# A change to a kernel

A Trainium2 kernel in raw Bass. Each change is traced through the code before it is run; then its result is given, and at the end why.

## The inputs

From the reference program:

~~~python
D_MODEL = 1024
BATCH = 1
SEQ = 512
DEPTH = 1
N_MEM = 256
CONV_CH = D_MODEL
CONV_WIDTH = 31
N_HEADS = 8
HEAD_DIM = D_MODEL // N_HEADS
ATTN_W = N_HEADS * HEAD_DIM
IDX_HEADS = 8
IDX_DIM = 64
TOPK_MAX = 256
Q_BLOCK = 128
X_HEADS = 4
X_HEAD_DIM = 128
X_W = X_HEADS * X_HEAD_DIM
D_FF = 4 * D_MODEL
EPS = 1e-6
IN_SIZES = (CONV_CH, CONV_CH, ATTN_W, ATTN_W, ATTN_W, IDX_HEADS * IDX_DIM, IDX_DIM, IDX_HEADS, D_MODEL, D_MODEL)
IN_WIDTH = sum(IN_SIZES)
ML_HEADS = 4
ML_QK = 64
ML_V = 128
ML_CONV = 4
ML_CHUNK = 64
MLA_HEADS = 8
MLA_NOPE = 64
MLA_ROPE = 32
MLA_V = 64
MLA_Q_RANK = 256
MLA_KV_RANK = 128
ROPE_THETA = 10000.0
D_FF_2 = 4 * D_MODEL
ML_WIDTH = ML_HEADS * ML_V
MLA_WIDTH = MLA_HEADS * MLA_V
MIX_WIDTH = ML_WIDTH + MLA_WIDTH
QK_COLS = 2 * ML_HEADS * ML_QK
GATE_COLS = 2 * ML_HEADS
IN_WIDTH_2 = QK_COLS + 2 * ML_WIDTH + GATE_COLS + MLA_Q_RANK + MLA_KV_RANK + MLA_ROPE
_drawn_inputs = setup_inputs
def setup_inputs(seed=0):
    out = dict(first_inputs(seed))
    for name, value in second_inputs(seed + 1).items():
        if name != "x":
            out[name + "_2"] = value
    return out
def setup_inputs(seed=0):
    import zlib
    import numpy as np
    out = dict(_drawn_inputs(seed))
    spreads = {}
    factors = {'norm_mix_g': 3.359,
     'b_gate': 8.0,
     'conv_ln_g': 5.128,
     'conv_ln_b': 5.342,
     'norm_x_g': 8.0,
     'norm_mem_g': 8.0,
     'conv_b_2': 15.195,
     'q_norm_2': 7.379,
     'kv_norm_2': 2.695,
     'norm_ffn_g': 4.187,
     'ml_head_norm_2': 7.511}
    for name, (base, spread) in spreads.items():
        noise = np.random.default_rng([zlib.crc32(name.encode()), seed]).standard_normal(out[name].shape)
        drawn = base * np.exp(spread * noise) if base else spread * noise
        out[name] = jnp.asarray(drawn.astype(out[name].dtype))
    for name, factor in factors.items():
        out[name] = (out[name] * factor).astype(out[name].dtype)
    return out
~~~

## The kernel

This version passes the check below. Parts that the changes do not touch are left out, as marked.

~~~python
from contextlib import ExitStack
import numpy as np
import concourse.bass as bass
from concourse import mybir
ALU = mybir.AluOpType
ACT = mybir.ActivationFunctionType
AX = mybir.AxisListType
F32 = mybir.dt.float32
F32R = mybir.dt.float32r
I32 = mybir.dt.int32
P = 128
D = 1024
KB = D // P
T = 512
# ... lines 15 to 20 left out
HEADS = 8
# ... lines 22 to 24 left out
XH = 4
ML_HEADS = 4
ML_QK = 64
ML_V = 128
ML_TAPS = 4
MLA_HEADS = 8
NOPE = 64
ROPE = 32
MLA_V = 64
FF_GROUPS = 4
RING = 4
# ... lines 36 to 41 left out
STAGES = [("MK", 4), ("MV", 4), ("QI", 4), ("KI", 1), ("C", 16), ("G", 16), ("V", 8), ("ATT", 16),
          ("CO", 8), ("AO", 8), ("MX", 8), ("QX", 4), ("OX", 4), ("FF1", 64), ("CQ", 2), ("CKV", 1),
          ("KR", 1), ("QK", 4), ("UQ", 2), ("UKV", 1), ("OA", 1), ("VM", 4), ("OM", 3), ("WO", 8), ("FF2", 64)]
CH = {}
_n = 0
for _name, _count in STAGES:
    CH[_name] = _n
    _n += _count
CHUNKS = _n
OUTS = [("MK", 4), ("MV", 2), ("QI", 4), ("KI", 1), ("C", 16), ("G", 16), ("V", 8), ("ATT", 16),
        ("CO", 8), ("AO", 8), ("MX", 8), ("QX", 4), ("OX", 8), ("FF1", 64), ("CQ", 2), ("CKV", 1),
        ("KR", 1), ("QK", 4), ("UQ", 8), ("UKV", 8), ("OA", 1), ("VM", 4), ("OM", 3), ("WO", 8), ("FF2", 64)]
# ... lines 54 to 70 left out
CONSTS = [("ident", P), ("ones", P), ("bias", T), ("maskT", P), ("misc", 8)]
CON = {}
_n = 0
for _name, _count in CONSTS:
    CON[_name] = _n
    _n += _count
NCONST = _n
EPS_COL, INV_COL, SIGN_COL, ONE_COL = 0, 1, 2, 3
TWO_PI = float(2 * np.pi)
PI_SAFE = float(np.nextafter(np.float32(np.pi), np.float32(0)))
PI_HI = 6.28125
PI_MID = float(np.float32(np.floor((TWO_PI - PI_HI) * 2.0 ** 21) / 2.0 ** 21))
PI_LO = float(np.float32(TWO_PI - PI_HI - PI_MID))
ROUND = 12582912.0
SEMAPHORES = """
angles centred cn_hi_done cn_ready cn_scaled conv_done convact_ready cq_squared f_hi f_ready f_sq
floors_done gains_ready gate_step gated gates_done gates_turned gcols_done hg_hi hg_ready ki_split
kr_moved kv_keys_done kv_odd kv_values_done late_landed ln_added ln_hi ln_inv ln_root ln_scaled ln_silu ln_squared
# ... lines 89 to 95 stand in the diff
uq_out vm_rows wi_copied wi_turned x2_done x2_gained y_pool y_scaled y_written rows_done
"""
CO_BESIDE = 3
ML_EVERY, ML_START = 7, 3
ML_END = ML_EVERY * (ML_HEADS - 1) + ML_START + 13
BESIDE = [3, 3, 2, 4, 4, 4, 4, 3, 3, 2, 0, 2, 2, 2, 1, 1, 2, 1, 2, 1, 1, 1, 2, 1, 2, 1, 1, 1]
BESIDE_DONE = {2: 0, 4: 1, 6: 2, 9: 3, 15: 4, 21: 5, 27: 6}
BESIDE_BANK = 7
CONV_AT = {0: 0, 1: 2, 5: 1, 8: 3}
SILU_AT = {4: (0, 2), 10: (1, 3)}
KEYS_AT = {0: (1,), 4: (2, 3), 8: (4, 5), 10: (6, 7)}
GATES_AT = 1
LN_MEAN_AT, LN_VAR_AT, LN_SCALE_AT, LN_SILU_AT, LN_SPLIT_AT = 4, 9, 12, 16, 17
MEM_SCALE_AT = 26
def program(nc, stream, xT, memT, cols_in, consts_in, pos_in, out):
    with ExitStack() as ctx:
        def sem(name):
            return ctx.enter_context(nc.semaphore(name))
        def at(name, shape, offset, dt=F32):
            return nc.alloc_sbuf_tensor_at(name, shape, dt, offset=offset)
        W0, A0, B0, C0 = 2048, 34816, 67584, 101376
        G0, H0, QK0, BIAS0, KX0, TMP0, CON0 = 134144, 166912, 183296, 191488, 199680, 207872, 220160
# ... lines 118 to 128 left out
        gate_c = at("gate_c", [P, KB, T], G0)
        gate_a = at("gate_a", [P, KB, T], G0 + 16384)
# ... lines 131 to 153 left out
        gcols = at("gcols", [P, 2, TB, ML_HEADS], small0 + 2528)
        fcols = at("fcols", [P, TB, ML_HEADS], small0 + 2656)
# ... lines 156 to 158 left out
        mem_raw = at("mem_raw", [P, KB, M], G0)
        mem_sq = at("mem_sq", [P, KB, M], G0 + 8192)
        mem_hi = at("mem_hi", [P, KB, M], G0 + 16384, F32R)
        mem_lo = at("mem_lo", [P, KB, M], G0 + 24576, F32R)
# ... lines 163 to 170 left out
        ln_rstd = at("ln_rstd", [P, T], small0 + 480)
        ln_sq = at("ln_sq", [P, KB, T], B0)
        qxT = at("qxT", [P, XH, T], G0)
        xo_hi = at("xo_hi", [P, XH, T], C0, F32R)
        xo_lo = at("xo_lo", [P, XH, T], C0 + 16384, F32R)
        ff_t = at("ff_t", [P, 2, T], TMP0)
        ff_f = at("ff_f", [P, 2, T], TMP0 + 4096)
        ssq_g = at("ssq_g", [P, T], TMP0 + 8192)
        sq_g = at("sq_g", [P, T], TMP0 + 10240)
        cq_sq = at("cq_sq", [P, 3, T], TMP0)
        cq_rstd = at("cq_rstd", [P, 2, T], TMP0 + 6144)
        cq = at("cq", [P, 3, T], C0)
        cn_hi = at("cn_hi", [P, 3, T], TMP0, F32R)
        cn_lo = at("cn_lo", [P, 3, T], C0 + 24576, F32R)
# ... lines 185 to 190 stand in the diff
        kh = at("kh", [P, MLA_HEADS, T], C0)
        gt = at("gt", [P, 6, T], B0)
        ropet = at("ropet", [P, 2, T], G0 + 24640)
        angle = at("angle", [P, 2, T], G0)
        rot = at("rot", [P, 2, T], B0 + 22528)
        krT = at("krT", [P, T], B0 + 26624)
        posi = at("posi", [P, T], G0 + 4096, I32)
        qrot = at("qrot", [P, 2, T], B0 + 28672)
        sT = at("sT", [P, 2, T], TMP0)
        decay = at("decay", [P, 2, T], B0 + 12288)
        negm_diag = at("negm_diag", [P, TB, P], B0 + 16384)
        mrow = at("mrow", [P, T], B0 + 18432)
        ml_square = at("ml_square", [P, T], B0 + 20480)
        ml_spread = at("ml_spread", [P, TB, P], C0 + 24576)
# ... lines 205 to 207 left out
        for k, hi, lo in ((4, B0 + 28672, B0 + 30720), (0, B0 + 2048, B0 + 4096), (5, C0 + 26624, C0 + 28672),
                          (6, C0 + 30720, B0 + 10240), (1, G0 + 28736, B0 + 26624)):
# ... lines 210 to 213 left out
        y_out = at("y_out", [P, KB, T], G0)
# ... lines 215 to 218 left out
        ident = con("ident", P)
# ... lines 220 to 225 left out
        w_lo_done = sem("w_lo_done")
# ... lines 227 to 234 left out
        sems = {n: sem(n) for n in SEMAPHORES.split()}
# ... lines 236 to 238 left out
        DSA_G, X_G, MLA_G = 0, HEADS, HEADS + XH
        def keys_of(G, qb):
            return M if X_G <= G < MLA_G else (qb + 1) * P
        def scale_of(G):
            if G < MLA_G:
                return float(P) ** -0.5
            return float(NOPE + ROPE) ** -0.5
        def bias_of(G, qb):
# ... lines 247 to 249 left out
            if G < X_G or G >= MLA_G:
                return con("bias", n, T - n)
            return con("bias", n, 0)
        def out_of(G):
            if G < X_G:
                return ps[2][:, :], c_hi[:, G, :], c_lo[:, G, :]
            if G < MLA_G:
                return ps[2][:, :], xo_hi[:, G - X_G, :], xo_lo[:, G - X_G, :]
            h = G - MLA_G
            r = slice(MLA_V * (h % 2), MLA_V * (h % 2) + MLA_V)
            return ps[2][r, :], mix_hi[ML_HEADS + h // 2][r, :], mix_lo[ML_HEADS + h // 2][r, :]
        def turned_bank(U):
            return ps[6 + U % 2] if U < 4 * MLA_G else ps[6]
# ... lines 263 to 265 left out
        def _(sp):
# ... lines 267 to 271 left out
            with sp.Fori(1, CHUNKS // RING) as i:
# ... lines 273 to 275 left out
                                 stream[bass.ds(RING * i + j, 1), :, :].rearrange("o p n -> (o p) n")
                                 ).then_inc(raw_landed[j], 16)
            for i in range(KB):
                if i in POOL_ADDS:
                    sp.wait_ge(sems["y_pool"], POOL_ADDS.index(i) + 1)
                else:
                    sp.wait_ge(sems["y_written"], len([j for j in range(i + 1) if j not in POOL_ADDS]))
                sp.dma_start(out[:, i, :], y_out[:, i, :]).then_inc(out_landed, 16)
            sp.wait_ge(out_landed, 16 * KB)
        @block.gpsimd
        def _(pool):
            nc.gpsimd.memset(conv_in[:, :, 0:PAD], 0.0).then_inc(sems["pad_zeroed"], 1)
            def remainder(c, j):
                pool.wait_ge(w_hi_done, c + 1)
                nc.gpsimd.tensor_tensor(w_lo[:, j, :], w_raw[:, j, :], w_hi[:, j, :].bitcast(F32),
# ... lines 291 to 299 stand in the diff
            for j in range(KB):
                nc.gpsimd.tensor_tensor(res[:, j, :], res[:, j, :], col("norm_final_g", j).to_broadcast([P, T]),
                                        ALU.mult).then_inc(sems["x2_gained"], 1)
            for j in range(KB):
                pool.wait_ge(sems["x2_gained"], j + 1)
                nc.gpsimd.tensor_tensor(res[:, j, :], res[:, j, :], rstd[:, :], ALU.mult).then_inc(sems["x2_done"], 1)
            def ml_lo(h):
                pool.wait_ge(sems["ml_hi"], h + 1)
                if h == 1:
                    pool.wait_ge(sems["rope_done"], MLA_HEADS)
                nc.gpsimd.tensor_tensor(mix_lo[h], hml[:, h % 2, :], mix_hi[h].bitcast(F32), ALU.subtract
                                        ).then_inc(sems["ml_ready"], 1)
            for c in range(CH["OM"], CH["WO"] + 1):
                remainder(c, c % RING)
            for h in range(ML_HEADS):
                ml_lo(h)
                if h < RING - 1:
                    remainder(CH["WO"] + 1 + h, 1 + h)
            with pool.Fori(mix + 1, last) as i:
                for j in range(RING):
                    remainder(RING * i + j, j)
            for j in range(AHEAD):
                remainder(CH["FF2"] + j, j)
            for j in range(1, KB):
                pool.wait_ge(sems["post_scaled"], j + 1)
                pool.wait_ge(sems["x2_done"], KB)
                nc.gpsimd.tensor_tensor(res[:, j, :], res[:, j, :], mixed[:, j, :], ALU.add
                                        ).then_inc(sems["post_added"], 1)
            remainder(CH["FF2"] + AHEAD, AHEAD)
            with pool.Fori(last + 1, CHUNKS // RING) as i:
                for j in range(RING):
                    remainder(RING * i + j, j)
# ... lines 332 to 336 left out
        def _(pe):
            def mm(o, l, r, start=True, stop=True):
                return nc.tensor.matmul(o, l, r, start=start, stop=stop)
            def three(o, wh, wl, xh, xl, start, stop):
                mm(o, wh, xh, start, False)
                mm(o, wh, xl, False, False)
                return mm(o, wl, xh, False, stop)
# ... lines 344 to 348 left out
            def chunk(c, slot, o, bank, hi, lo, width=T, ready=None, base=0, first=None, ks=range(KB)):
                if ks[0] == 0:
                    pe.wait_ge(w_lo_done, c + 1)
# ... lines 352 to 360 left out
            def stage(name, n, hi, lo, width=T, ready=None, base=0):
# ... lines 362 to 367 left out
                with pe.Fori(0, n // RING) as i:
# ... lines 369 to 371 left out
            def token_major(c0, o0, blocks, hi, lo, ready=None, base=0, beside=None):
                for t in range(RING):
# ... lines 374 to 376 left out
                    pe.wait_ge(w_lo_done, c0 + t + 1)
                    for b in range(blocks):
                        if t == 0:
                            bank_free(o0 + b)
                        for kk in range(2):
# ... lines 382 to 387 left out
                            mm(o, xh, wh, k == 0, False)
                            mm(o, xh, wl, False, False)
                            m = mm(o, xl, wh, False, k == KB - 1)
# ... lines 391 to 393 left out
            def stat(n, bank, parts, width=T):
                for k, (s, v, part) in enumerate(parts):
                    if s is not None:
                        pe.wait_ge(s, v)
                    m = mm(ps[bank][:, 0:width], ones, part, k == 0, k == len(parts) - 1)
                m.then_inc(sems["stat_ready"], 1)
            def token_scales(squares, src, n, part=None, last=None):
                if part in (None, 0):
# ... lines 402 to 404 left out
                    for tb in range(TB):
                        b = slice(tb * P, (tb + 1) * P)
                        m = mm(ps[STAT][:, tb:tb + 1], src[:, b], ones[:, 0:1], True, last is None)
                        if last is not None:
                            m = mm(ps[STAT][:, tb:tb + 1], last[1][:, b], ones[:, 0:1], False, True)
                    m.then_inc(sems["stat_ready"], 1)
                if part in (None, 1):
                    pe.wait_ge(sems["spread_done"], n)
                    for tb in range(TB):
                        m = mm(ps[5][:, tb * P:(tb + 1) * P], ones, spread[:, tb, :])
                    m.then_inc(sems["scales_ready"], 1)
            def attend(G0, n_heads, score, value, hook=None):
                n_units = 4 * n_heads
                def scores(n):
                    U, G, qb = 4 * G0 + n, G0 + n // 4, n % 4
                    if U >= 2:
                        pe.wait_ge(sems["p_ready"], U - 1)
                    score(G, qb, ps[4 + U % 2][:, 0:keys_of(G, qb)]).then_inc(sems["s_ready"], 1)
                def turn(n):
                    U, G, qb = 4 * G0 + n, G0 + n // 4, n % 4
                    pe.wait_ge(sems["p_scaled"], U + 1)
                    if U >= 2:
                        pe.wait_ge(sems["pT_copied"], U - 1 if U < 4 * MLA_G else U)
                    for kb in range(keys_of(G, qb) // P):
                        r = slice(kb * P, (kb + 1) * P)
                        m = nc.tensor.transpose(turned_bank(U)[:, r], probs[:, U % 2, r], ident)
                    m.then_inc(sems["pT_ready"], 1)
                def values_out(n):
                    U, G, qb = 4 * G0 + n, G0 + n // 4, n % 4
# ... lines 434 to 437 left out
                    for kb in range(nk):
                        m = mm(out_of(G)[0][:, qb * P:(qb + 1) * P], value(G, kb),
                               probsT[:, U % 2, kb * P:(kb + 1) * P], kb == 0, kb == nk - 1)
                    m.then_inc(sems["pv_done"], 1)
# ... lines 442 to 458 left out
            pe.wait_ge(sems["qi_split"], 2)
            stage("KI", 1, a_hi, a_lo)
            pe.wait_ge(sems["mem_added"], 3)
            mm(ps[4][:, 0:M], ones, mem_sq[:, 0, :])
            for b in range(MB):
                m = mm(ps[4][:, M + b:M + b + 1], mem_sq[:, 0, b * P:(b + 1) * P], ones[:, 0:1])
# ... lines 465 to 467 left out
            for tb in range(TB):
                m = nc.tensor.transpose(ps[5][:, tb * IDX_HEADS:(tb + 1) * IDX_HEADS],
                                        wi_rows[0:IDX_HEADS, tb * P:(tb + 1) * P],
                                        ident[0:IDX_HEADS, 0:IDX_HEADS])
            m.then_inc(sems["wi_turned"], 1)
            for n in range(3 * IDX_HEADS):
                qb, h = 1 + n // IDX_HEADS, n % IDX_HEADS
                r = slice(IDX_DIM * (h % 2), IDX_DIM * (h % 2) + IDX_DIM)
                if n >= 2:
                    pe.wait_ge(sems["relu_ready"], n - 1)
                o, keys, b = ps[6 + n % 2][:, 0:(qb + 1) * P], slice(0, (qb + 1) * P), slice(qb * P, (qb + 1) * P)
                if n == 0:
                    pe.wait_ge(sems["qi_split"], IDX_HEADS)
                    pe.wait_ge(sems["ki_split"], 2)
                mm(o, qi_parts[:, h, b], ki_hi[:, keys], True, False)
                mm(o, qi_parts[r, h, b], ki_lo[r, keys], False, True).then_inc(sems["logits_ready"], 1)
# ... lines 484 to 499 left out
            def dsa_score(G, qb, o):
                pe.wait_ge(evac_act, O["ATT"] + 2 * G + 2)
                return mm(o, qT[:, G % 2, qb * P:(qb + 1) * P], kT[:, G % 2, 0:(qb + 1) * P])
            def dsa_hook(n):
# ... lines 504 to 510 left out
                if n in (LN_MEAN_AT, LN_VAR_AT):
                    pe.wait_ge(sems["ln_added"], (KB - 1) * (1 if n == LN_MEAN_AT else 2))
                    mm(ps[3][:, :], ones, ln_rstd[:, :]).then_inc(sems["ln_sum"], 1)
# ... lines 514 to 537 left out
            def x_score(G, qb, o):
# ... lines 539 to 542 left out
                return mm(o, qxT[:, h, qb * P:(qb + 1) * P], kxT[:, h, :])
            attend(X_G, XH, x_score, lambda G, kb: vx[:, kb, (G - X_G) * P:(G - X_G + 1) * P], x_hook)
            for j in range(XH):
                c = CH["OX"] + j
                pe.wait_ge(w_lo_done, c + 1)
# ... lines 548 to 559 left out
            def feed_forward(name, s, hset, norm):
# ... lines 561 to 570 left out
                with pe.Fori(1, FF_GROUPS) as g:
# ... lines 572 to 577 left out
            stage("CQ", 2, a_hi, a_lo, ready=sems["hg_ready"], base=2 * KB)
# ... lines 579 to 583 left out
            for tb in range(TB):
                m = nc.tensor.transpose(ps[6][:, tb * P:(tb + 1) * P], ssq[:, tb * P:(tb + 1) * P], ident)
# ... lines 586 to 592 left out
            for t in range(2):
                c = CH["UQ"] + t
                pe.wait_ge(w_lo_done, c + 1)
                for j in range(4):
                    o = O["UQ"] + 4 * t + j
                    bank_free(o)
                    for k in range(2):
                        if t == 0 and j == 0:
                            pe.wait_ge(sems["cn_ready"], k + 1)
# ... lines 602 to 608 left out
            pe.wait_ge(w_lo_done, c + 1)
            pe.wait_ge(sems["cn_ready"], 3)
# ... lines 611 to 623 left out
            chunk(CH["OA"], CH["OA"] % RING, O["OA"], O["OA"] % RING, a_hi, a_lo)
            def turn_gates():
                pe.wait_ge(evac_dve, O["VM"] - DVE_FROM)
                pe.wait_ge(sems["gates_done"], 1)
                for tb in range(TB):
                    for i, row in enumerate((0, 3)):
                        c = (i * TB + tb) * ML_HEADS
                        m = nc.tensor.transpose(ps[3][:, c:c + ML_HEADS], gt[0:ML_HEADS, row, tb * P:(tb + 1) * P],
                                                ident[0:ML_HEADS, 0:ML_HEADS])
                m.then_inc(sems["gates_turned"], 1)
            def values_step(tb, k):
                c, o = CH["VM"] + k // 2, O["VM"] + tb
                if tb == 0 and k % 2 == 0:
                    pe.wait_ge(w_lo_done, c + 1)
# ... lines 638 to 642 left out
                mm(bank, xh, wh, k == 0, False)
                mm(bank, xh, wl, False, False)
                m = mm(bank, xl, wh, False, k == KB - 1)
                if tb == TB - 1 and k % 2 == 1:
                    m.then_inc(chunk_done, 1)
                elif k == KB - 1:
                    m.then_inc(sems["vm_rows"], 1)
            def gate_step(j, k):
                c, o = CH["OM"] + j, O["OM"] + j
                if k == 0:
                    pe.wait_ge(evac_dve, o - DVE_FROM)
                chunk(c, c % RING, None, BESIDE_BANK, a_hi, a_lo, ks=range(k, k + 1))
            def beside(n):
                for u in range(sum(BESIDE[:n]), sum(BESIDE[:n + 1])):
                    if u < TB * KB:
                        values_step(u // KB, u % KB)
                    else:
                        gate_step(u // KB - TB, u % KB)
            pe.wait_ge(evac_dve, O["OA"] - DVE_FROM)
# ... lines 662 to 684 stand in the diff
                    pe.wait_ge(sems["ml_sT"], u + 1)
                    if h == 0:
                        pe.wait_ge(evac_dve, O["VM"] + jb + 1 - DVE_FROM)
                    if jb == 0 and h >= 1:
                        pe.wait_ge(sems["ml_num"], h)
                        pe.wait_ge(sems["ml_gated"], h)
                    part = sT[:, u % 2, 0:T - jb * P]
                    mm(num[:, jb * P:T], v_ml[:, jb, h * ML_V:(h + 1) * ML_V], part, jb == 0, jb == TB - 1)
                    for qb in range(jb, TB):
                        m = mm(dn[:, qb:qb + 1], part[:, (qb - jb) * P:(qb - jb + 1) * P], ones[:, 0:1],
                               jb == 0 and qb == 0, jb == TB - 1)
                    m.then_inc(sems["ml_out"], 1)
                if st == 8:
                    pe.wait_ge(sems["ml_sq"], h + 1)
                    pe.wait_ge(sems["ml_den"], h + 1)
                    for tb in range(TB):
                        m = mm(dn[:, TB + tb:TB + tb + 1], ml_square[:, tb * P:(tb + 1) * P], ones[:, 0:1])
                    m.then_inc(sems["ml_sum"], 1)
                if st == 10:
                    pe.wait_ge(sems["ml_spread"], h + 1)
                    for tb in range(TB):
                        m = mm(dn[:, tb * P:(tb + 1) * P], ones, ml_spread[:, tb, :])
                    m.then_inc(sems["ml_scale"], 1)
            def ml_hook(n):
                if n == GATES_AT:
                    turn_gates()
                beside(n)
                for h in range(ML_HEADS):
                    ml_step(h, n - ML_START - ML_EVERY * h)
            def mla_score(G, qb, o):
                h = G - MLA_G
# ... lines 716 to 722 stand in the diff
            def wo_step(j, i):
                c, o, k = CH["WO"] + j, O["WO"] + j, order[i]
                if i == 0:
                    pe.wait_ge(w_lo_done, c + 1)
                    if j == 0:
                        pe.wait_ge(evac_dve, O["WO"] - DVE_FROM)
                    elif j == 1:
                        pe.wait_ge(sems["pT_copied"], 4 * (MLA_G + MLA_HEADS))
                    else:
                        bank_free(o)
                if j == 0 and k < ML_HEADS:
                    pe.wait_ge(sems["ml_ready"], k + 1)
                elif j == 0:
                    pe.wait_ge(sems["o_ready"], MLA_G + 2 * (k - ML_HEADS) + 2)
# ... lines 737 to 749 left out
            def norm_pre_mlp(k):
                pe.wait_ge(sems["res_sq"], 4 * KB + k + 1)
                mm(ps[STAT][:, :], ones, sq[:, k % 2, :], k == 0, k == KB - 1).then_inc(sems["post_summed"], 1)
# ... lines 753 to 756 left out
        def _(act):
# ... lines 758 to 775 left out
            def empty(c, o, dst, rows=slice(0, P), width=T, row_block=None):
# ... lines 777 to 781 left out
            def attend(G0, n_heads, hook=None, after=None):
                n_units = 4 * n_heads
                def exps(n):
                    U, G, qb = 4 * G0 + n, G0 + n // 4, n % 4
# ... lines 786 to 788 left out
                    r = slice(0, keys_of(G, qb))
                    A.activation(probs[:, U % 2, r], ps[4 + U % 2][:, r], ACT.Exp, bias=negmax[:, U % 2:U % 2 + 1],
                                 scale=-1.0, accum_out=rowsum[:, U % 2:U % 2 + 1]).then_inc(sems["p_ready"], 1)
                def turned(n):
                    U, G, qb = 4 * G0 + n, G0 + n // 4, n % 4
                    act.wait_ge(sems["pT_ready"], U + 1)
                    if U >= 2:
                        act.wait_ge(sems["pv_done"], U - 1)
                    r = slice(0, keys_of(G, qb))
                    A.copy(probsT[:, U % 2, r], turned_bank(U)[:, r]).then_inc(sems["pT_copied"], 1)
                def out_hi(G):
                    o, hi, _ = out_of(G)
                    act.wait_ge(sems["pv_done"], 4 * (G + 1))
                    if G == MLA_G + MLA_HEADS - 2:
# ... lines 803 to 806 left out
                for n in range(n_units):
# ... lines 808 to 812 left out
                    if n % 4 == 0 and n >= 4:
                        out_hi(G0 + n // 4 - 1)
                    if after is not None:
                        after(n)
                out_hi(G0 + n_heads - 1)
# ... lines 818 to 846 left out
            low, high = slice(0, IDX_DIM), slice(IDX_DIM, 2 * IDX_DIM)
# ... lines 848 to 895 left out
            def dsa_hook(n):
# ... lines 897 to 911 left out
                if n == LN_SILU_AT:
                    for k in range(KB):
                        act.wait_ge(sems["ln_scaled"], k + 1)
                        A.activation(conv_io[:, k, :], conv_io[:, k, :], ACT.Silu, bias=col("conv_ln_b", k)
# ... lines 916 to 923 left out
            act.wait_ge(sems["pv_done"], 4 * X_G)
# ... lines 925 to 931 left out
            def residual(e, hset, i, gain, dst_hi, done, src=None, gain_g=None):
# ... lines 933 to 936 left out
                if e == 4 and i >= 2:
                    act.wait_ge(sems["post_summed"], i - 1)
                elif e == 5 and i < 2:
                    act.wait_ge(sems["post_summed"], KB - 1 + i)
# ... lines 941 to 983 left out
            def feed_forward(name, s, last, beside=None):
                ff_group(name, s, 0, beside=beside)
                with act.Fori(1, FF_GROUPS - 1) as g:
# ... lines 987 to 989 left out
            act.wait_ge(sems["pv_done"], 4 * MLA_G)
            act.dma_start(posi[:, :], pos_in.to_broadcast([P, T])).then_inc(sems["late_landed"], 16)
            rr = slice(NOPE, NOPE + ROPE)
# ... lines 993 to 1000 left out
            round_to(CH["CQ"])
            root(4, rstd[:, :], STAT, 1.0 / D)
            round_to(CH["CQ"] + 1)
# ... lines 1004 to 1006 left out
            for i in range(3):
                act.wait_ge(evac_dve, O["CQ"] + i + 1 - DVE_FROM)
                A.activation(cq_sq[:, i, :], cq[:, i, :], ACT.Square).then_inc(sems["cq_squared"], 1)
                round_to(CH["CQ"] + 1 + i)
            act.wait_ge(evac_dve, O["KR"] + 1 - DVE_FROM)
            g4 = slice(0, ML_HEADS)
            A.activation(gt[g4, 0, :], krT[g4, :], ACT.Identity, bias=col("b_gates_2", 0, p1=ML_HEADS)
                         ).then_inc(sems["gate_step"], 1)
            A.copy(gt[g4, 1, :], krT[32:32 + ML_HEADS, :]).then_inc(sems["gate_step"], 1)
            act.wait_ge(sems["gate_step"], 2)
            A.activation(gt[g4, 2, :], gt[g4, 1, :], ACT.Abs, bias=col("b_gates_2", 1, p1=ML_HEADS)
                         ).then_inc(sems["gate_step"], 1)
            act.wait_ge(sems["gate_step"], 3)
            A.activation(gt[g4, 2, :], gt[g4, 2, :], ACT.Exp, scale=-1.0).then_inc(sems["gate_step"], 1)
            act.wait_ge(sems["gate_step"], 4)
            A.activation(gt[g4, 2, :], gt[g4, 2, :], ACT.Ln, bias=con("misc", 1, ONE_COL, p1=ML_HEADS)
                         ).then_inc(sems["gate_step"], 1)
            A.copy(rot[NOPE:NOPE + ROPE, 1, :], krT[96:128, :]).then_inc(sems["kr_moved"], 1)
# ... lines 1025 to 1033 left out
            def open_gate(j):
                act.wait_ge(evac_dve, (O["OA"] if j == 0 else O["OM"] + j - 1) + 1 - DVE_FROM)
                A.activation(ogate[:, j, :], ogate[:, j, :], ACT.Sigmoid).then_inc(sems["o_gated"], 1)
            for t in range(2):
                c, o = CH["UQ"] + t, O["UQ"] + 4 * t
                round_to(c)
                act.wait_ge(sems["uq_out"], 3 * t + 3)
                A.copy(qh[0:NOPE, 4 * t + 1, :], ps[(o + 2) % RING][NOPE:2 * NOPE, :]).then_inc(sems["q_moved"], 1)
                act.wait_ge(chunk_done, c + 1)
                A.copy(qh[0:NOPE, 4 * t + 3, :], ps[(o + 3) % RING][NOPE:2 * NOPE, :]).then_inc(sems["q_moved"], 1)
                act.wait_ge(sems["rope_q"], t + 1)
                if t == 1:
                    for j in range(4):
                        act.wait_ge(sems["kv_keys_done"], j + 1)
                        A.copy(kh[0:NOPE, 2 * j + 1, :], ps[(O["UKV"] + j) % RING][NOPE:2 * NOPE, :]
                               ).then_inc(sems["kv_odd"], 1)
                for i in range(4):
                    A.copy(qh[rr, 4 * t + i, :], qrot[ROPE * i:ROPE * (i + 1), t, :]).then_inc(sems["q_roped"], 1)
            round_to(CH["UKV"])
            round_to(CH["OA"])
            open_gate(0)
            round_to(CH["VM"])
            def ml_step(h, st):
# ... lines 1057 to 1061 left out
                if 2 <= st < 2 + TB:
                    jb = st - 2
                    u = 4 * h + jb
# ... lines 1065 to 1067 left out
                    g = gcols[:, 0, jb, h:h + 1]
                    m = A.activation(decay[:, u % 2, 0:P], negm_diag[:, jb, :], ACT.Exp, bias=g)
                    if jb < TB - 1:
                        m = A.activation(decay[:, u % 2, P:T - jb * P], mrow[:, (jb + 1) * P:T], ACT.Exp,
# ... lines 1072 to 1079 left out
                    act.wait_ge(sems["ml_var"], h + 1)
                    A.activation(mcol[:, 3, :], mcol[:, 2, :], ACT.Sqrt).then_inc(sems["ml_root"], 1)
                if st == 11:
                    act.wait_ge(sems["ml_gated"], h + 1)
                    if h == 2:
                        act.wait_ge(chunk_done, CH["WO"])
                    A.copy(mix_hi[h], hml[:, h % 2, :]).then_inc(sems["ml_hi"], 1)
            cast_at = {9: CH["VM"] + 2, 10: CH["VM"] + 3, 11: CH["OM"], 16: CH["OM"] + 1, 22: CH["OM"] + 2, 28: CH["WO"]}
            def ml_hook(n):
                if n == GATES_AT + 1:
                    act.wait_ge(sems["gcols_done"], 1)
                    A.activation(fcols[:, :, :], gcols[:, 1, :, :], ACT.Exp, scale=-1.0).then_inc(sems["floors_done"], 1)
                if n in cast_at:
                    round_to(cast_at[n])
                for h in range(ML_HEADS):
# ... lines 1095 to 1101 stand in the diff
            for n in range(4 * MLA_HEADS, ML_END):
                ml_hook(n)
            for j in range(KB):
                round_to(CH["WO"] + j)
                if j < KB - 1:
                    residual(3, None, j, None, None, (evac_dve, O["WO"] + j + 1 - DVE_FROM), src=mixed)
                else:
                    act.wait_ge(chunk_done, CH["WO"] + j + 1)
                    act.wait_ge(sems["ssq_added"], 4 * KB - 2)
                    A.activation(sq[:, j % 2, :], ps[(O["WO"] + j) % RING][:, :], ACT.Square).then_inc(sems["res_sq"], 1)
            root(8, ncol[:, :], STAT, 1.0 / D, TB)
            for j in range(KB):
                residual(4, 3, j, col("norm_pre_mlp_2", j), a_hi,
                         (sems["post_added"], j) if j else (sems["post_first"], 1))
            root(9, rstd[:, :], STAT, 1.0 / D, sums=(sems["post_summed"], KB))
# ... lines 1117 to 1120 left out
        def _(dve):
# ... lines 1122 to 1128 left out
            def spread_columns(c, dst, done):
                for tb in range(TB):
                    m = V.tensor_scalar(dst[:, tb, :], ident, c[:, tb:tb + 1], None, ALU.mult)
# ... lines 1132 to 1140 left out
            def attend(G0, n_heads, hook=None):
                n_units = 4 * n_heads
                def mask(n):
                    U, G, qb = 4 * G0 + n, G0 + n // 4, n % 4
                    b = U % 2
                    dve.wait_ge(sems["s_ready"], U + 1)
                    if U >= 2:
                        dve.wait_ge(sems["p_ready"], U - 1)
                    r = slice(0, keys_of(G, qb))
# ... lines 1150 to 1152 left out
                def normalise(n):
                    U, G, qb = 4 * G0 + n, G0 + n // 4, n % 4
                    b = U % 2
                    dve.wait_ge(sems["p_ready"], U + 1)
# ... lines 1157 to 1159 left out
                    V.tensor_scalar(p, p, rowinv[:, b:b + 1], None, ALU.mult).then_inc(sems["p_scaled"], 1)
                mask(0)
                mask(1)
                for n in range(n_units):
# ... lines 1164 to 1168 left out
                    if n % 4 == 0 and n >= 4:
                        out_lo(G0 + n // 4 - 1)
                out_lo(G0 + n_heads - 1)
# ... lines 1172 to 1195 left out
            low, high = slice(0, IDX_DIM), slice(IDX_DIM, 2 * IDX_DIM)
            def split_indexer(j):
                dve.wait_ge(evac_act, O["QI"] + j + 1)
                bank = ps_of(O["QI"] + j)
                for n, (own, other) in enumerate(((low, high), (high, low))):
                    if j < 4:
                        V.tensor_tensor(qi_parts[other, 2 * j + n, :], bank[own, :],
                                        qi_parts[own, 2 * j + n, :].bitcast(F32), ALU.subtract
                                        ).then_inc(sems["qi_split"], 1)
# ... lines 1205 to 1210 left out
            for n, half in enumerate((4, 2, 1)):
# ... lines 1212 to 1251 left out
            dve.wait_ge(sems["pad_zeroed"], 1)
            dve.wait_ge(sems["stat_root"], 2)
            with dve.Fori(0, KB // 2) as r:
# ... lines 1255 to 1260 left out
                for k in range(TAPS):
                    for e in range(2):
# ... lines 1263 to 1265 left out
                        if k == 0:
# ... lines 1267 to 1269 left out
                            continue
# ... lines 1271 to 1409 left out
            def feed_forward(name, s, dst, last, beside=None):
                ff_group(name, s, 0, dst, beside=beside)
                with dve.Fori(1, FF_GROUPS - 1) as g:
# ... lines 1413 to 1423 left out
            rr = slice(NOPE, NOPE + ROPE)
# ... lines 1425 to 1429 left out
            def rotary(j):
# ... lines 1431 to 1434 left out
                if KB < j < KB + 3:
# ... lines 1436 to 1440 left out
                    for i, part in enumerate((PI_HI, PI_MID, PI_LO)):
# ... lines 1442 to 1462 left out
            for i in range(2):
                dve.wait_ge(chunk_done, CH["CQ"] + i + 1)
                V.tensor_tensor(cq[:, i, :], ps_of(O["CQ"] + i), rt[:, :], ALU.mult).then_inc(evac_dve, 1)
# ... lines 1466 to 1471 left out
            V.memset(qk_in[:, :, 0:ML_TAPS - 1], 0.0).then_inc(sems["qk_pad"], 1)
            dve.wait_ge(sems["qk_pad"], 1)
# ... lines 1474 to 1477 left out
            taps = [0]
            def qk_conv(j):
                dve.wait_ge(evac_dve, O["QK"] + j + 1 - DVE_FROM)
                for k in range(ML_TAPS):
                    x, w = qk_in[:, j, k:k + T], col("conv_w_2", j * ML_TAPS + k)
                    if k == 0:
                        V.tensor_scalar(qk_ml[:, j, :], x, w, col("conv_b_2", j), ALU.mult, ALU.add
                                        ).then_inc(sems["ml_conv"], 1)
                    else:
                        dve.wait_ge(sems["ml_conv"], taps[0])
                        V.scalar_tensor_tensor(out=qk_ml[:, j, :], in0=x, scalar=w, in1=qk_ml[:, j, :],
                                               op0=ALU.mult, op1=ALU.add).then_inc(sems["ml_conv"], 1)
                    taps[0] += 1
            qk_out(0)
            inverse(6, cq_rstd[:, 0, :])
            inverse(7, cq_rstd[:, 1, :])
            qk_out(1)
            for i in range(3):
                g = col("q_norm_2", i) if i < 2 else col("kv_norm_2")
                V.scalar_tensor_tensor(out=cq[:, i, :], in0=cq[:, i, :], scalar=g, in1=cq_rstd[:, i // 2, :],
                                       op0=ALU.mult, op1=ALU.mult).then_inc(sems["cn_scaled"], 1)
            qk_out(2)
            g4 = slice(0, ML_HEADS)
            steps = [0]
            def chained(ins):
                ins.then_inc(sems["row_step"], 1)
# ... lines 1504 to 1509 stand in the diff
                                ).then_inc(sems["cn_ready"], 1)
            dve.wait_ge(sems["kr_moved"], 1)
            dve.wait_ge(sems["rope_step"], 15)
            chained(V.tensor_tensor(rot[rr, 0, :], krT[rr, :], cosT[rr, :], ALU.mult))
            chained(V.tensor_tensor(rot[rr, 1, :], rot[rr, 1, :], sinT[rr, :], ALU.mult))
            chained(V.tensor_tensor(krT[rr, :], rot[rr, 0, :], rot[rr, 1, :], ALU.add))
            qk_out(3)
            dve.wait_ge(sems["gate_step"], 5)
            chained(V.tensor_scalar(gt[g4, 1, :], gt[g4, 1, :], col("b_gates_2", 1, p1=ML_HEADS), 0.0,
                                    ALU.add, ALU.min))
            chained(V.tensor_tensor(gt[g4, 1, :], gt[g4, 1, :], gt[g4, 2, :], ALU.subtract))
            chained(V.tensor_tensor_scan(gt[g4, 3, :], gt[g4, 1, :], gt[g4, 5, :], 0.0, ALU.add, ALU.add))
            for t in range(2):
                o = O["UQ"] + 4 * t
                for i, table in enumerate((cosT, sinT)):
# ... lines 1525 to 1530 left out
                for i in range(2):
                    dve.wait_ge(sems["q_moved"], 2 * t + i + 1)
                    V.tensor_copy(qh[0:NOPE, 4 * t + 2 * i, :], ps_of(o + 2 + i)[0:NOPE, :]).then_inc(evac_dve, 1)
            V.tensor_copy(kh[rr, 0, :], krT[rr, :]).then_inc(sems["rope_done"], 1)
            for j in range(4):
                dve.wait_ge(sems["kv_odd"], j + 1)
                V.tensor_copy(kh[0:NOPE, 2 * j, :], ps_of(O["UKV"] + j)[0:NOPE, :]).then_inc(evac_dve, 1)
# ... lines 1538 to 1543 left out
            chained(V.tensor_tensor(gt[g4, 0, :], gt[g4, 0, :], gt[g4, 3, :], ALU.subtract))
            chained(V.tensor_tensor_scan(gt[g4, 4, :], gt[g4, 5, :], gt[g4, 0, :], 0.0, ALU.add, ALU.max))
            V.tensor_tensor(gt[g4, 3, :], gt[g4, 3, :], gt[g4, 4, :], ALU.add).then_inc(sems["gates_done"], 1)
            def gate_out(j, bank):
                V.tensor_tensor(ogate[:, j, :], bank, rt[:, :], ALU.mult).then_inc(evac_dve, 1)
            dve.wait_ge(chunk_done, CH["OA"] + 1)
            gate_out(0, ps_of(O["OA"]))
# ... lines 1551 to 1562 left out
            def ml_step(h, st):
# ... lines 1564 to 1572 left out
                if 3 <= st < 3 + TB:
                    jb = st - 3
                    u = 4 * h + jb
                    dve.wait_ge(sems["ml_s"], u + 1)
# ... lines 1577 to 1579 left out
                    w = slice(0, T - jb * P)
                    V.scalar_tensor_tensor(out=sT[:, u % 2, w], in0=ps[3][:, w], scalar=float(ML_QK) ** -0.5,
                                           in1=decay[:, u % 2, w], op0=ALU.mult, op1=ALU.mult
                                           ).then_inc(sems["ml_sT"], 1)
                if st == 7:
                    dve.wait_ge(sems["ml_out"], 4 * (h + 1))
                    dve.wait_ge(sems["floors_done"], 1)
                    for i, sign in enumerate((-1.0, 1.0)):
# ... lines 1588 to 1602 left out
                    V.scalar_tensor_tensor(out=mcol[:, 2, :], in0=ps[1][:, TB:2 * TB], scalar=1.0 / ML_V,
                                           in1=mcol[:, 1, :], op0=ALU.mult, op1=ALU.add).then_inc(sems["ml_var"], 1)
                if st == 9:
                    dve.wait_ge(sems["ml_root"], h + 1)
                    V.reciprocal(mcol[:, 3, :], mcol[:, 3, :]).then_inc(sems["ml_inv"], 1)
                    dve.wait_ge(sems["ml_inv"], h + 1)
                    spread_columns(mcol[:, 3, :], ml_spread, sems["ml_spread"])
                if st == 10:
                    dve.wait_ge(sems["ml_scale"], h + 1)
                    dve.wait_ge(sems["ml_num"], h + 1)
                    V.tensor_tensor(hm, hm, ps[1][:, :], ALU.mult).then_inc(sems["ml_gated"], 1)
            def ml_hook(n):
                for h in range(ML_HEADS):
                    ml_step(h, n - ML_START - ML_EVERY * h)
                for h in KEYS_AT.get(n, ()):
# ... lines 1618 to 1623 stand in the diff
                                  ps[3][:, 0:2 * TB * ML_HEADS].rearrange("p (i t h) -> p i t h", i=2, t=TB)
                                  ).then_inc(sems["gcols_done"], 1)
                if n in BESIDE_DONE:
                    beside_out(BESIDE_DONE[n])
            attend(MLA_G, MLA_HEADS, ml_hook)
            for n in range(4 * MLA_HEADS, ML_END):
                ml_hook(n)
            for j in range(KB):
                dve.wait_ge(chunk_done, CH["WO"] + j + 1)
                if j == KB - 1:
                    dve.wait_ge(sems["res_sq"], 4 * KB)
                V.tensor_copy(mixed[:, j, :], wo_bank(j)[:, :]).then_inc(evac_dve, 1)
                add_square(3, j)
            token_scales(8, 2)
            for j in range(KB):
                V.scalar_tensor_tensor(out=mixed[:, j, :], in0=mixed[:, j, :], scalar=col("norm_post_mix_2", j),
                                       in1=ps[5][:, :], op0=ALU.mult, op1=ALU.mult).then_inc(sems["post_scaled"], 1)
                if j == 0:
                    dve.wait_ge(sems["x2_done"], KB)
                    dve.wait_ge(sems["post_scaled"], 1)
                    V.tensor_tensor(res[:, 0, :], res[:, 0, :], mixed[:, 0, :], ALU.add).then_inc(sems["post_first"], 1)
# ... lines 1645 to 1666 left out
def _stream(i):
    w1, w2 = i["w_in"][0], i["w_in_2"][0]
    kv, chunks = i["wx_kv"][0], []
    def blocks(w, n, c0=0):
        chunks.extend(_block(w, slice(c0 + P * j, c0 + P * (j + 1))) for j in range(n))
    def rows(w, c0):
        chunks.extend(_block(w[2 * P * t:2 * P * (t + 1)], slice(c0, c0 + T)) for t in range(4))
# ... lines 1674 to 1698 left out
    for j in range(XH):
        chunks.append(np.concatenate([_block(wo, slice(P * (2 * j + r), P * (2 * j + r + 1))) for r in range(2)], 1))
# ... lines 1701 to 1705 left out
    o0 = 2 * ML_HEADS * ML_QK
    o1 = o0 + ML_HEADS * ML_V
    o2 = o1 + ML_HEADS * ML_V
    o3 = o2 + 2 * ML_HEADS
# ... lines 1710 to 1714 left out
    kr[:, 0:ML_HEADS] = w2[:, o2:o2 + ML_HEADS]
    kr[:, 32:32 + ML_HEADS] = w2[:, o2 + ML_HEADS:o3]
    kr[:, 64:96] = w2[:, o5:]
    kr[:, 96:112] = w2[:, o5 + ROPE // 2:]
    kr[:, 112:128] = w2[:, o5:o5 + ROPE // 2]
# ... lines 1720 to 1722 left out
    per = NOPE + ROPE
    uq = uq.reshape(2 * P, MLA_HEADS, per)
    for h in range(0, MLA_HEADS, 4):
        rotated = uq[:, h:h + 4, NOPE:]
        swapped = np.concatenate([rotated[:, :, ROPE // 2:], rotated[:, :, 0:ROPE // 2]], 2)
        plain = uq[:, h:h + 4, 0:NOPE].reshape(2 * P, 4 * NOPE)
        parts = [rotated.reshape(2 * P, P), swapped.reshape(2 * P, P), plain[:, 0:P], plain[:, P:]]
        chunks.append(np.concatenate([_block(w, slice(0, P)) for w in parts], 1))
    ukv = i["w_ukv_2"][0].reshape(P, MLA_HEADS, NOPE + MLA_V)
    chunks.append(np.concatenate([ukv[:, :, 0:NOPE].reshape(P, -1), ukv[:, :, NOPE:].reshape(P, -1)], 1))
    blocks(w2, 1, o1)
    rows(w2, o0)
    blocks(w2, ML_HEADS - 1, o1 + P)
# ... lines 1736 to 1739 left out
def _packed(i):
    c = np.zeros((P, NCOLS), np.float32)
    for name, n in COLS:
# ... lines 1743 to 1746 left out
        elif name == "b_gates_2":
            c[0:ML_HEADS, COL[name]:COL[name] + 2] = i[name][0].reshape(2, ML_HEADS).T
# ... lines 1749 to 1751 left out
def _constants():
    c = np.zeros((P, NCONST), np.float32)
    c[:, CON["ident"]:CON["ident"] + P] = np.eye(P, dtype=np.float32)
# ... lines 1755 to 1761 left out
    inv = (1.0 / (np.float32(10000.0) ** (np.arange(0, ROPE, 2, dtype=np.float32) / ROPE))).astype(np.float32)
    c[:, misc + INV_COL] = np.tile(inv, P // (ROPE // 2))
    c[:, misc + SIGN_COL] = np.tile(np.repeat([-1.0, 1.0], ROPE // 2), P // ROPE)
# ... lines 1765 to 1788 left out
~~~

## The check

Each version is built for the chip and then run in the instruction-level simulator with its race detector on. The run must end, and the outputs must be finite and agree with the reference within bounds. A version can fail by a data race, a semaphore race, a deadlock, NaN or inf, wrong values, a read of memory that it has not written, or a refusal by the build. The simulator fills memory that was never written with NaN and refuses most reads of bytes that still belong to an earlier tile.

## Change 1, to the kernel above

~~~diff
--- before.py
+++ after.py
@@ -89,7 +89,7 @@
 ln_sum logits_ready mean2 mem_added mem_scaled mem_squared mix_added mix_hi mix_ready ml_conv ml_decay
 ml_den ml_diag ml_floor ml_gated ml_hi ml_inv ml_mrow ml_num ml_out ml_ready ml_root ml_rows ml_s ml_sT
 ml_scale ml_spread ml_sq ml_sum ml_var norm2 o_gated o_hi o_ready ox_first pT_copied pT_ready p_inv
-p_ready p_scaled pad_zeroed post_added post_first post_scaled post_summed pv_done q_moved q_roped qi_split qk_pad
+p_ready p_scaled pad_zeroed q_zeroed qk_rows_zeroed post_added post_first post_scaled post_summed pv_done q_moved q_roped qi_split qk_pad
 qk_silu relu_ready res_sq res_sqg rope_done rope_q rope_step row_step rstd_ready rt_cols rt_done
 rt_turned s_masked s_ready scales_ready score_added score_masked sines spread_done squares squares_added
 ssq_added ssqg_added start_hi start_ready start_scaled stat_ready stat_root tap_done topk_done topk_step
@@ -185,6 +185,7 @@
         ogate = at("ogate", [P, ML_HEADS, T], C0 + 16384)
         qk_in = at("qk_in", [P, 4, ML_TAPS - 1 + T], G0)
         qk_ml = at("qk_ml", [P, 4, T], G0 + 8256)
+        q_ml = [at(f"q_ml{h}", [P, T], o) for h, o in enumerate((G0, G0 + 4128, G0 + 2080, G0 + 6208))]
         v_ml = at("v_ml", [P, TB, ML_HEADS * ML_V], G0 + 16448)
         v_mla = [at(f"v_mla{i}", [P, TB // 2, MLA_HEADS * MLA_V], o) for i, o in enumerate((B0 + 22528, G0 + 24640))]
         qh = at("qh", [P, MLA_HEADS, T], BIAS0)
@@ -291,9 +292,22 @@
                                         ALU.subtract).then_inc(w_lo_done, 1)
             last = CH["FF2"] // RING
             mix = CH["WO"] // RING
-            with pool.Fori(0, CH["OA"] // RING) as i:
+            spare = slice(NOPE + ROPE, P)
+            with pool.Fori(0, CH["CQ"] // RING) as i:
                 for j in range(RING):
                     remainder(RING * i + j, j)
+            pool.wait_ge(sems["pv_done"], 4 * MLA_G)
+            pool.wait_ge(w_lo_done, CH["CQ"] // RING * RING)
+            nc.gpsimd.memset(qh[spare, :, :], 0.0).then_inc(sems["qk_rows_zeroed"], 1)
+            pool.wait_ge(sems["qk_rows_zeroed"], 1)
+            for c in range(CH["CQ"] // RING * RING, CH["UQ"]):
+                remainder(c, c % RING)
+            pool.wait_ge(sems["cn_ready"], 3)
+            pool.wait_ge(w_lo_done, CH["UQ"])
+            nc.gpsimd.memset(kh[spare, :, :], 0.0).then_inc(sems["qk_rows_zeroed"], 1)
+            pool.wait_ge(sems["qk_rows_zeroed"], 2)
+            for c in range(CH["UQ"], CH["OA"]):
+                remainder(c, c % RING)
             for c in range(CH["OA"], CH["OM"]):
                 remainder(c, c % RING)
             pool.wait_ge(sems["rstd_ready"], 8)
@@ -662,23 +676,22 @@
             pe.wait_ge(sems["rstd_ready"], 8)
             num, dn, shared = ps[0], ps[1], ps[3]
             def ml_step(h, st):
-                r = slice(ML_QK * (h % 2), ML_QK * (h % 2) + ML_QK)
                 if st == 0:
                     if h >= 1:
                         pe.wait_ge(sems["ml_sT"], 4 * h)
                     else:
                         pe.wait_ge(sems["gcols_done"], 1)
-                    mm(shared[:, :], ident[0:ML_HEADS, h:h + 1].to_broadcast([ML_HEADS, P]), gt[0:ML_HEADS, 4, :]
+                    mm(shared[:, :], ident[:, h:h + 1].to_broadcast([P, P]), gt[:, 4, :]
                        ).then_inc(sems["ml_rows"], 1)
                 if 3 <= st < 3 + TB:
                     jb = st - 3
                     if jb == 0:
                         pe.wait_ge(sems["ml_mrow"], h + 1)
-                        pe.wait_ge(sems["qk_silu"], 2 if h < 2 else 4)
+                        pe.wait_ge(sems["qk_silu"], 3 if h < 2 else 6)
                     else:
                         pe.wait_ge(sems["ml_sT"], 4 * h + jb)
-                    mm(shared[:, 0:T - jb * P], qk_ml[r, 2 + h // 2, jb * P:(jb + 1) * P],
-                       qk_ml[r, h // 2, jb * P:T]).then_inc(sems["ml_s"], 1)
+                    mm(shared[:, 0:T - jb * P], qk_ml[:, 2 + h // 2, jb * P:(jb + 1) * P],
+                       q_ml[h][:, jb * P:T]).then_inc(sems["ml_s"], 1)
                 if 4 <= st < 4 + TB:
                     jb = st - 4
                     u = 4 * h + jb
@@ -716,7 +729,8 @@
                 if qb == 0:
                     pe.wait_ge(sems["rope_done"], h + 1)
                     pe.wait_ge(sems["q_roped"], h + 1)
-                return mm(o, qh[0:NOPE + ROPE, h, qb * P:(qb + 1) * P], kh[0:NOPE + ROPE, h, 0:(qb + 1) * P])
+                return mm(o, qh[:, h, qb * P:(qb + 1) * P], kh[:, h, 0:(qb + 1) * P])
+            pe.wait_ge(sems["qk_rows_zeroed"], 2)
             attend(MLA_G, MLA_HEADS, mla_score,
                    lambda G, kb: v_mla[kb // 2][:, kb % 2, (G - MLA_G) * MLA_V:(G - MLA_G + 1) * MLA_V], ml_hook)
             order = (4, 5, 6, 0, 1, 2, 7, 3)
@@ -1095,7 +1109,13 @@
                     ml_step(h, n - ML_START - ML_EVERY * h)
                 for i, j in enumerate(SILU_AT.get(n, ())):
                     act.wait_ge(sems["ml_conv"], ML_TAPS * (len(SILU_AT[4]) * (n > 4) + i + 1))
-                    A.activation(qk_ml[:, j, :], qk_ml[:, j, :], ACT.Silu).then_inc(sems["qk_silu"], 1)
+                    if j >= 2:
+                        A.activation(qk_ml[:, j, :], qk_ml[:, j, :], ACT.Silu).then_inc(sems["qk_silu"], 1)
+                        continue
+                    act.wait_ge(sems["q_zeroed"], 2 * (j + 1))
+                    for e in range(2):
+                        r = slice(ML_QK * e, ML_QK * e + ML_QK)
+                        A.activation(q_ml[2 * j + e][r, :], qk_ml[r, j, :], ACT.Silu).then_inc(sems["qk_silu"], 1)
                 if BESIDE_DONE.get(n - 1, 0) >= TB:
                     open_gate(BESIDE_DONE[n - 1] - TB + 1)
             attend(MLA_G, MLA_HEADS, after=ml_hook)
@@ -1504,6 +1524,7 @@
                 steps[0] += 1
                 dve.wait_ge(sems["row_step"], steps[0])
             chained(V.memset(gt[g4, 5, :], 0.0))
+            chained(V.memset(gt[:, 4, :], 0.0))
             for i in range(3):
                 dve.wait_ge(sems["cn_hi_done"], i + 1)
                 V.tensor_tensor(cn_lo[:, i, :], cq[:, i, :], cn_hi[:, i, :].bitcast(F32), ALU.subtract
@@ -1618,6 +1639,11 @@
                     V.tensor_copy(kh[rr, h, :], krT[rr, :]).then_inc(sems["rope_done"], 1)
                 if n in CONV_AT:
                     qk_conv(CONV_AT[n])
+                    if CONV_AT[n] >= 2:
+                        dve.wait_ge(sems["ml_conv"], taps[0])
+                        for e in range(2):
+                            V.memset(q_ml[2 * (CONV_AT[n] - 2) + e][ML_QK * (1 - e):ML_QK * (2 - e), :], 0.0
+                                     ).then_inc(sems["q_zeroed"], 1)
                 if n == GATES_AT:
                     dve.wait_ge(sems["gates_turned"], 1)
                     V.tensor_copy(gcols[:, :, :, :],
~~~

### Trace

**Step 1. The hunks in order.**
- SEMAPHORES gains `q_zeroed` and `qk_rows_zeroed`.
- `q_ml`, four fp32 [P, T] tensors, is laid over `qk_in` at G0.
- Pool: the remainder loop is cut at CQ and at UQ, with memsets of `qh[96:128]` and `kh[96:128]` placed between.
- PE `ml_step`: the row broadcast and the score matmul use all 128 rows. `qk_silu` counts become 3 and 6.
- PE `mla_score`: K goes from 96 to 128, with one wait on `qk_rows_zeroed`.
- ACT: Silu of the query blocks goes into `q_ml`, by halves.
- DVE: a memset of `gt[:, 4, :]`, and memsets of the unused halves of `q_ml`.

**Step 2. Does `q_ml` overwrite parts of `qk_in` still to be read?**
One `qk_in` block is 515 × 4 = 2060 bytes. Blocks lie at 0–2060, 2060–4120, 4120–6180 and 6180–8240 past G0. `q_ml` heads lie at 0–2048 (h0), 4128–6176 (h1), 2080–4128 (h2) and 6208–8256 (h3). So h0 is in block 0, h1 in block 2, h2 in block 1 plus the first 8 bytes of block 2, and h3 in block 3 plus the gap below `qk_ml` at 8256. No two heads overlap.

`CONV_AT = {0: 0, 1: 2, 5: 1, 8: 3}`. At n=1, after blocks 0 and 2, `dve.wait_ge(sems["ml_conv"], taps[0])` waits for 8, then heads 0 and 1 are cleared. Blocks 1 and 3 are untouched by those bytes. At n=8 the wait is for 16, then heads 2 and 3 are cleared. All four convolutions have then completed. The wait is on completion, so reads by the earlier DVE instructions are finished.

**Step 3. Are the right halves cleared and filled?**
For e=0 the memset covers rows 64:128 and ACT writes rows 0:64 of `q_ml[2j]`. For e=1 it is the other way round. Head h formerly read rows 64·(h%2) of block h//2, which is h = 2j + e. Every row of `q_ml[h]` is written before PE reads it. The key operand holds both heads' finite keys, and the other head's rows meet zeros.

**Step 4. Do the counts around Silu agree?**
ACT n=4: j=0 waits `ml_conv` 4 and `q_zeroed` 2, which DVE raises at n=1 after `ml_conv` 8. So ACT's write into h1, over block 2, follows the convolution of block 2. It adds 2 to `qk_silu`; j=2 waits 8 and adds 1, total 3. At n=10, j=1 waits 12 and `q_zeroed` 4, then j=3 waits 16: total 6.

PE asks 3 for h<2 and 6 otherwise. Head 0 asks at n = 3+3 = 6 and head 2 at n = 3+14+3 = 20, both after the ACT hook that supplies the count. Each semaphore has one incrementing engine, so no count can be met by another increment. `q_zeroed` reaches PE through ACT's wait, so the memset is ordered before the matmul.

**Step 5. Is the wide broadcast matmul fed by written bytes?**
`ident[:, h:h + 1].to_broadcast([P, P])` selects row h of `gt[:, 4, :]`. Rows 4 to 127 were not written before; now `chained(V.memset(gt[:, 4, :], 0.0))` writes them. The later scan into `gt[g4, 4, :]` follows several `chained` waits, so the overwrite is ordered. PE reaches it through `gcols_done`, which DVE raises afterwards. The added `steps[0]` count is carried by every later `chained` wait; no printed line outside uses a literal for `row_step`.

**Step 6. Does something live sit at B0+8192–10240 on partitions 4 to 127?**
Printed tenants of B0 from CQ on: mix 0 at 2048–6144, mix 6 low at 10240–12288, `decay` at 12288, `negm_diag` at 16384, then upwards. None of these touches that range. Older tenants belong to stages before CQ; row 5, memset in the line before, lies next to it. Lines 118 to 128 and 210 to 213 are left out, so unseen names there are not judged.

**Step 7. Can Pool's memset of `qh` meet a reader?**
CQ is chunk 165, so `CQ // RING` is 41 and the loop does 0–163. `pv_done >= 4 * MLA_G` means the cross attention's value matmuls are complete, and with them the scores that precede them on PE. `qh` spans 191488–207872, exactly the BIAS0 and KX0 areas. FF1's last chunks are still running, but its printed scratch (`ff_t`, `ff_f`, `ssq_g`, `sq_g`) starts at TMP0 = 207872, the first byte past `qh`. The later `qh` writes go to rows 0:64 and 64:96, which are other partitions.

**Step 8. And the memset of `kh`?**
`kh` at C0 covers `cq` (6144 bytes). Readers of `cq` are the squares, the scaling, `cn_hi` and `cn_lo`. `cn_ready` 3 is raised by the third `cn_lo` subtraction, which itself waited `cn_hi_done` 3. All readers are done. `cn_lo` is at C0+24576 and `ogate` at C0+16384, the end of `kh`. Rows 96:128 are never written again by the printed copies.

**Step 9. Does holding chunk 173 for `cn_ready` close a cycle?**
UQ is 173, UKV 175 and OA 176. Pool does 0–163, then 164–172, then waits, then 173–175, then 176 on: no chunk is missing or repeated, and the slot is c % 4. `cn_ready` needs CQ and CKV evacuated, their statistics, and DVE past `qk_out(2)`, chunk 171. Pool has issued every remainder to 172 before the wait. PE's UQ chunks come after these stages, and the printed ACT `round_to(CH["UQ"])` comes after the left-out lines that presumably hold `cn_hi`. Those lines, 1025 to 1033, are unseen; nothing printed there needs chunk 173 first. No cycle is seen.

**Step 10. Legality.**
Pool memsets SBUF only, 32 partitions from 96. DVE memsets start at 0 or 64. The operands of each changed matmul begin at partition 0 and stay fp32 on both sides. PE's `pe.wait_ge(sems["qk_rows_zeroed"], 2)` stands before `attend`, so every MLA score sees both clears. Two more semaphores are added; the full count is not printed, though the visible lists are far below the 256 that the Trainium skill (Architecture) gives.

**Step 11. How long does `q_ml` now live?**
Head 3 reads until n = 3+21+6 = 30, where `qk_in` was dead after n=8. The printed reuse of G0 is `y_out`, written at the end after FF2; the other G0 tenants over these bytes (such as `gate_c`, `mem_raw`, `angle`, `posi`, `qxT`) are earlier, and mix 1 at G0+28736 is far away. The place of `hml` (left out) is a tenant that could matter, and no printed line puts it there.

**Step 12. Weighing.**
No fault was found in the printed lines. The riskiest new access is `q_ml` over `qk_in`, closed by `dve.wait_ge(sems["ml_conv"], taps[0])` and by ACT's wait on `q_zeroed`. What remains is a hidden tenant of G0, of B0+8192 or of the `qh` area during FF1, which could show as a race or as a refused read. The version is expected to pass.

Verdict before the run: it passes the check (chance of passing: 80 in 100).

### Result

The version passed the check. It also gave the right result on a Trainium2 chip.

## Why change 1 passed

A near version failed with a data race:

~~~text
RaceCondition: Single-core race (core 0)
WRITE(q_ml1_118) without proper synchronization with prior op READ(qk_in_115) which is DVE instruction #983, but this WRITE is only synchronized with DVE instructions through #982.
[cut]
~~~

From that version to this one:

~~~diff
--- before.py
+++ after.py
@@ -1641,4 +1641,5 @@
                     qk_conv(CONV_AT[n])
                     if CONV_AT[n] >= 2:
+                        dve.wait_ge(sems["ml_conv"], taps[0])
                         for e in range(2):
                             V.memset(q_ml[2 * (CONV_AT[n] - 2) + e][ML_QK * (1 - e):ML_QK * (2 - e), :], 0.0
~~~

The tightest place is the clearing of `q_ml[1]` on DVE at n=1. `q_ml[1]` lies at G0+4128 to 6176, inside block 2 of `qk_in` (G0+4120 to 6180), and `qk_conv(2)` has only just been issued.

Inside `qk_conv` each later tap waits for the taps before it. Nothing there waits for the fourth tap, which also reads block 2. The added `dve.wait_ge(sems["ml_conv"], taps[0])` asks for 8 at n=1, so all eight taps of blocks 0 and 2 have completed before either memset.

The near version differs by that line alone. Its message says the write to `q_ml1` is ordered after DVE instructions through #982, while the read of `qk_in` is #983. Likely #983 is the fourth tap of block 2 and the write is the e=1 memset, held only by the in-loop wait for 7. `q_ml[0]` lies over block 0, whose four taps are within those 7.

The message gives the deciding rule: a DVE write over bytes an earlier DVE instruction reads needs a wait or an explicit drain that covers that instruction. The Trainium skill's Vector page measures a read after a write as unsafe without one; for a write after a read it does not say. The near version on a chip: not run.

The trace in hindsight. Step 2 decided it: it placed `q_ml` byte by byte on `qk_in` and closed the overlap with the wait for 8 at n=1 and for 16 at n=8, the very line the near version lacks. Steps 3 and 4 closed the halves and the counts 3 and 6.



Step 6 left B0+8192 open, step 7 the `qh` area, step 11 the place of `hml`; all rested on left-out lines. Step 9 guessed ("presumably hold `cn_hi`"), and step 5's "were not written before" had no printed support for the bytes, since `ln_sq` spans B0 to B0+16384. The pass settles that no race or deadlock arises there in the simulator; the chip run adds only a right result.

To carry over. When a tensor is laid over a buffer that the same DVE queue has just read, check that a wait or an explicit drain covers the last reader before the first write, not only the waits inside the reading loop.
